# Batched A·Bᵀ kernel moved from pooled tiles to fixed buffers with hand-written semaphores, a fixed load/store order and a TensorE loop

A Trainium2 kernel in Tile, reviewed for correctness before it was run.

## The reference

~~~python
import numpy as np
def setup_inputs():
    batch, m, k, n = 16, 512, 512, 512
    return {
        "a": np.random.randn(batch, m, k).astype(np.float32),
        "b": np.random.randn(batch, n, k).astype(np.float32),
    }
def reference(a: np.ndarray, b: np.ndarray) -> np.ndarray:
    return np.matmul(a, b.transpose(0, 2, 1)).astype(np.float32)
import numpy as _np_drawn
_drawn = setup_inputs
def setup_inputs():
    _np_drawn.random.seed(41569602)
    return _drawn()
~~~

## The kernel before

This version passed the check below.

~~~python
from contextlib import ExitStack
import concourse.bass as bass
import concourse.tile as tile
from concourse import bass_utils, mybir
from concourse._compat import with_exitstack
from concourse.masks import make_identity
@with_exitstack
def kernel_body(
    ctx: ExitStack,
    tc: tile.TileContext,
    a: bass.AP,
    b: bass.AP,
    out: bass.AP,
):
    nc = tc.nc
    P = 128
    batch, M, K = a.shape
    _, N, _ = b.shape
    J = M // P
    KO = K // P
    HP = P // 2
    f32 = mybir.dt.float32
    bf16 = mybir.dt.bfloat16
    AHEAD = 3
    const = ctx.enter_context(tc.tile_pool(name="ident", bufs=1))
    ident = const.tile([P, P], bf16)
    make_identity(nc, ident)
    apool = ctx.enter_context(tc.tile_pool(name="a_pool", bufs=3))
    bpool = ctx.enter_context(tc.tile_pool(name="b_pool", bufs=3))
    hpool = ctx.enter_context(tc.tile_pool(name="h_pool", bufs=3))
    tpool = ctx.enter_context(tc.tile_pool(name="t_pool", bufs=2))
    opool = ctx.enter_context(tc.tile_pool(name="o_pool", bufs=6))
    tppool = ctx.enter_context(tc.tile_pool(name="tp_pool", bufs=4, space=bass.MemoryType.PSUM))
    ppool = ctx.enter_context(tc.tile_pool(name="p_pool", bufs=4, space=bass.MemoryType.PSUM))
    def load(u, split):
        a_sb = apool.tile([P, 2 * J, K], f32, tag="a")
        b_sb = bpool.tile([P, 2 * J, K], f32, tag="b")
        if split:
            for e in range(2):
                for dst, src in ((a_sb, a), (b_sb, b)):
                    nc.sync.dma_start(
                        dst[:, e * J:(e + 1) * J, :],
                        src[2 * u + e].rearrange("(p j) k -> p j k", j=J),
                    )
        else:
            for dst, src in ((a_sb, a), (b_sb, b)):
                nc.sync.dma_start(
                    dst[:],
                    src[2 * u:2 * u + 2].rearrange("e (p j) k -> (e p) j k", j=2 * J),
                )
        return a_sb, b_sb
    def halve(src, e, tag):
        half = hpool.tile([P, J, K], bf16, tag="h" + tag)
        nc.vector.tensor_copy(out=half[:], in_=src[:, e * J:(e + 1) * J, :])
        return half
    def turn_pair(halves, is_a):
        turned = tpool.tile([P, KO, 2 * J * P], bf16, tag="ta" if is_a else "tb")
        for ko in range(KO):
            tp = tppool.tile([P, 2 * J, P], bf16, tag="tp")
            for j in range(2 * J):
                nc.tensor.transpose(
                    tp[:, j, :], halves[j // J][:, j % J, ko * P:(ko + 1) * P], ident[:]
                )
            if is_a:
                for e in range(2):
                    nc.scalar.copy(
                        out=turned[:, ko, e * J * P:(e + 1) * J * P].rearrange(
                            "k (j p h) -> k j p h", j=J, h=2
                        ),
                        in_=tp[:, :, e * HP:(e + 1) * HP].rearrange("k (h j) p -> k j p h", h=2),
                    )
            else:
                nc.vector.tensor_copy(
                    out=turned[:, ko, :], in_=tp[:].rearrange("k j p -> k (j p)")
                )
        return turned
    def turn_single(half, is_a):
        turned = tpool.tile([P, KO, J * P], bf16, tag="ta" if is_a else "tb")
        copy = nc.scalar.copy if is_a else nc.vector.tensor_copy
        for ko in range(0, KO, 2):
            tp = tppool.tile([P, 2, J * P], bf16, tag="tp")
            for h in range(2):
                for j in range(J):
                    nc.tensor.transpose(
                        tp[:, h, j * P:(j + 1) * P],
                        half[:, j, (ko + h) * P:(ko + h + 1) * P],
                        ident[:],
                    )
            copy(out=turned[:, ko:ko + 2, :], in_=tp[:])
        return turned
    def multiply(aT, bT, groups):
        o_sb = opool.tile([P, J, N], f32, tag="o")
        for j in range(J):
            ps = ppool.tile([P, N], f32, tag="p")
            for ko in range(KO):
                nc.tensor.matmul(
                    ps[:], aT(ko, j), bT(ko), start=(ko == 0), stop=(ko == KO - 1)
                )
            nc.scalar.copy(
                out=o_sb[:, j, :].rearrange("m (p j) -> m p j", j=groups),
                in_=ps[:].rearrange("m (j p) -> m p j", j=groups),
            )
        return o_sb
    def store(i, o_sb):
        nc.sync.dma_start(out[i].rearrange("(p j) n -> p j n", j=J), o_sb[:])
    pairs = batch // 2
    loaded = {}
    with tc.manual_schedule():
        for u in range(AHEAD):
            loaded[u] = load(u, u == pairs - 1)
        for u in range(pairs):
            a_sb, b_sb = loaded.pop(u)
            if u < pairs - 1:
                a_h = [halve(a_sb, e, "a") for e in range(2)]
                b_h = [halve(b_sb, e, "b") for e in range(2)]
                aT = turn_pair(a_h, True)
                bT = turn_pair(b_h, False)
                for e in range(2):
                    o_sb = multiply(
                        lambda ko, j: aT[:, ko, (e * J + j) * P:(e * J + j + 1) * P],
                        lambda ko: bT[:, ko, :].rearrange("k (j p) -> k j p", j=2 * J)[
                            :, :, e * HP:(e + 1) * HP
                        ],
                        2 * J,
                    )
                    store(2 * u + e, o_sb)
            else:
                for e in range(2):
                    a_h = halve(a_sb, e, "a")
                    b_h = halve(b_sb, e, "b")
                    aT = turn_single(a_h, True)
                    bT = turn_single(b_h, False)
                    o_sb = multiply(
                        lambda ko, j: aT[:, ko, j * P:(j + 1) * P],
                        lambda ko: bT[:, ko, :],
                        J,
                    )
                    store(2 * u + e, o_sb)
            if u + AHEAD < pairs:
                loaded[u + AHEAD] = load(u + AHEAD, u + AHEAD == pairs - 1)
_INS = ['a', 'b']
_OUTS = [((16, 512, 512), 'float32')]
def kernel(**inputs):
    import numpy as _np
    import concourse.bacc as _bacc
    import concourse.tile as _tile
    from concourse import mybir as _mybir
    from concourse.bass_utils import run_bass_kernel_spmd as _run
    nc = _bacc.Bacc("TRN2", target_bir_lowering=False, num_devices=1)
    arrays, args = {}, []
    for name in _INS:
        a = _np.ascontiguousarray(inputs[name])
        if a.dtype.kind in "iu":
            a = a.astype(_np.int64)
        arrays[f"in_{name}_dram"] = a
        args.append(nc.dram_tensor(f"in_{name}_dram", a.shape, _mybir.dt.from_np(a.dtype), kind="ExternalInput").ap())
    for i, (shape, dtype) in enumerate(_OUTS):
        dt = _mybir.dt.from_np(_np.dtype(dtype))
        args.append(nc.dram_tensor(f"out_{i}_dram", shape, dt, kind="ExternalOutput").ap())
    with _tile.TileContext(nc) as tc:
        kernel_body(tc, *args)
    r = _run(nc, [arrays], core_ids=[0])
    got = tuple(r.results[0][f"out_{i}_dram"] for i in range(len(_OUTS)))
    return got[0]
~~~

## The change

The kernel computes sixteen 512×512 products a·bᵀ, two batches at a time, by casting to bf16, transposing both operands on TensorE and multiplying into PSUM. The rewrite replaces Tile's pools and generated synchronisation with fixed SBUF and PSUM buffers inside one critical section, with each engine's stream and semaphores written out. Seven load slots and seven output slots are driven by a fixed `ORDER` of DMAs on the sync queue. TensorE runs an eight-trip loop whose constant waits work because each wait subtracts what it consumed.

~~~diff
--- before.py
+++ after.py
@@ -18,127 +18,171 @@
     _, N, _ = b.shape
     J = M // P
     KO = K // P
     HP = P // 2
+    pairs = batch // 2
     f32 = mybir.dt.float32
     bf16 = mybir.dt.bfloat16
-    AHEAD = 3
-    const = ctx.enter_context(tc.tile_pool(name="ident", bufs=1))
-    ident = const.tile([P, P], bf16)
-    make_identity(nc, ident)
-    apool = ctx.enter_context(tc.tile_pool(name="a_pool", bufs=3))
-    bpool = ctx.enter_context(tc.tile_pool(name="b_pool", bufs=3))
-    hpool = ctx.enter_context(tc.tile_pool(name="h_pool", bufs=3))
-    tpool = ctx.enter_context(tc.tile_pool(name="t_pool", bufs=2))
-    opool = ctx.enter_context(tc.tile_pool(name="o_pool", bufs=6))
-    tppool = ctx.enter_context(tc.tile_pool(name="tp_pool", bufs=4, space=bass.MemoryType.PSUM))
-    ppool = ctx.enter_context(tc.tile_pool(name="p_pool", bufs=4, space=bass.MemoryType.PSUM))
-    def load(u, split):
-        a_sb = apool.tile([P, 2 * J, K], f32, tag="a")
-        b_sb = bpool.tile([P, 2 * J, K], f32, tag="b")
-        if split:
-            for e in range(2):
-                for dst, src in ((a_sb, a), (b_sb, b)):
-                    nc.sync.dma_start(
-                        dst[:, e * J:(e + 1) * J, :],
-                        src[2 * u + e].rearrange("(p j) k -> p j k", j=J),
-                    )
-        else:
-            for dst, src in ((a_sb, a), (b_sb, b)):
+    NL = 7
+    NO = 7
+    ORDER = "LLLLLLSLLSLSSLSLLLSLSSLLSSSSSSSS"
+    def sbuf(name, shape, dtype):
+        return ctx.enter_context(nc.sbuf_tensor(name, shape, dtype))
+    def sem(name):
+        return tc.alloc_semaphore(name)
+    with tc.tile_critical(no_gpsimd_drain=True):
+        ident = sbuf("ident", [P, P], bf16)
+        zero = sbuf("zero", [P, P], f32)
+        ld = [sbuf(f"ld{i}", [P, 2 * J, K], f32) for i in range(NL)]
+        ha = sbuf("ha", [P, 2 * J, K], bf16)
+        hb = sbuf("hb", [P, 2 * J, K], bf16)
+        ta = sbuf("ta", [P, KO, 2 * J * P], bf16)
+        tb = sbuf("tb", [P, KO, 2 * J * P], bf16)
+        ob = [sbuf(f"ob{i}", [P, J, N], f32) for i in range(NO)]
+        tp = ctx.enter_context(nc.psum_tensor("tp", [P, 4, 2 * J, P], bf16))
+        ps = ctx.enter_context(nc.psum_tensor("ps", [P, 4, N], f32))
+        s_set = sem("s_set")
+        s_warm = sem("s_warm")
+        s_ld = [sem(f"s_ld{i}") for i in range(NL)]
+        s_ld0 = sem("s_ld0_second")
+        s_st = [sem(f"s_st{i}") for i in range(NO)]
+        s_half = sem("s_half")
+        s_ca = sem("s_ca")
+        s_cb = sem("s_cb")
+        s_ta = sem("s_ta")
+        s_tb = sem("s_tb")
+        s_ea = sem("s_ea")
+        s_eb = sem("s_eb")
+        s_mm = sem("s_mm")
+        s_pv = sem("s_pv")
+        s_out = sem("s_out")
+        nc.gpsimd.memset(ident[:], 0.0).then_inc(s_set, 1)
+        nc.gpsimd.wait_ge(s_set, 1)
+        nc.gpsimd.affine_select(
+            out=ident[:], in_=ident[:], compare_op=mybir.AluOpType.not_equal, fill=1.0,
+            base=0, pattern=[[-1, P]], channel_multiplier=1,
+        ).then_inc(s_set, 1)
+        nc.gpsimd.memset(zero[:], 0.0).then_inc(s_set, 1)
+        n_ld = n_st = 0
+        for what in ORDER:
+            if what == "L":
+                u, slot = n_ld // 2, n_ld % NL
+                src = (a if n_ld % 2 == 0 else b)[2 * u:2 * u + 2].rearrange(
+                    "e (p j) k -> (e p) j k", j=2 * J
+                )
+                if n_ld >= NL:
+                    v = (n_ld - NL) // 2
+                    if (n_ld - NL) % 2 == 0:
+                        nc.sync.wait_ge(s_half, 2 * v + 2)
+                    else:
+                        nc.sync.wait_ge(s_tb, KO * v + 1)
+                if n_ld == 0:
+                    nc.sync.dma_start(ld[0][:, :J, :], src[:, :J, :]).then_inc(s_ld[0], 16)
+                    nc.sync.dma_start(ld[0][:, J:, :], src[:, J:, :]).then_inc(s_ld0, 16)
+                else:
+                    nc.sync.dma_start(ld[slot][:], src).then_inc(s_ld[slot], 16)
+                n_ld += 1
+            else:
+                slot = n_st % NO
+                if n_st == 0:
+                    nc.sync.wait_ge(s_warm, 16)
+                nc.sync.wait_ge(s_out, n_st + 1)
                 nc.sync.dma_start(
-                    dst[:],
-                    src[2 * u:2 * u + 2].rearrange("e (p j) k -> (e p) j k", j=2 * J),
-                )
-        return a_sb, b_sb
-    def halve(src, e, tag):
-        half = hpool.tile([P, J, K], bf16, tag="h" + tag)
-        nc.vector.tensor_copy(out=half[:], in_=src[:, e * J:(e + 1) * J, :])
-        return half
-    def turn_pair(halves, is_a):
-        turned = tpool.tile([P, KO, 2 * J * P], bf16, tag="ta" if is_a else "tb")
-        for ko in range(KO):
-            tp = tppool.tile([P, 2 * J, P], bf16, tag="tp")
-            for j in range(2 * J):
-                nc.tensor.transpose(
-                    tp[:, j, :], halves[j // J][:, j % J, ko * P:(ko + 1) * P], ident[:]
-                )
-            if is_a:
+                    out[n_st].rearrange("(p j) n -> p j n", j=J), ob[slot][:]
+                ).then_inc(s_st[slot], 16)
+                n_st += 1
+        for n in range(batch - NO, batch):
+            nc.sync.wait_ge(s_st[n % NO], 16 * (n // NO + 1))
+        for u in range(pairs):
+            for x, (h, s_c, s_t) in enumerate(((ha, s_ca, s_ta), (hb, s_cb, s_tb))):
+                n = 2 * u + x
+                landed = 16 * (n // NL + 1)
+                nc.vector.wait_ge(s_ld[n % NL], landed)
+                if u:
+                    nc.vector.wait_ge(s_t, KO * u)
+                nc.vector.tensor_copy(
+                    out=h[:, :J, :], in_=ld[n % NL][:, :J, :]
+                ).then_inc(s_half, 1)
+                if n == 0:
+                    nc.vector.wait_ge(s_ld0, 16)
+                nc.vector.tensor_copy(
+                    out=h[:, J:, :], in_=ld[n % NL][:, J:, :]
+                ).then_inc(s_c, 1)
+            for ko in range(KO):
+                nc.vector.wait_ge(s_tb, KO * u + ko + 1)
+                nc.vector.tensor_copy(
+                    out=tb[:, ko, :],
+                    in_=tp[:, (2 * ko + 1) % 4].rearrange("k j p -> k (j p)"),
+                ).then_inc(s_eb, 1)
+        nc.scalar.wait_ge(s_set, 3)
+        nc.scalar.wait_ge(s_ld0, 16)
+        nc.scalar.dma_start(
+            out[0].rearrange("(p j) n -> p j n", j=J)[:, 0, :P], zero[:]
+        ).then_inc(s_warm, 16)
+        for u in range(pairs):
+            for ko in range(KO):
+                nc.scalar.wait_ge(s_ta, KO * u + ko + 1)
                 for e in range(2):
-                    nc.scalar.copy(
-                        out=turned[:, ko, e * J * P:(e + 1) * J * P].rearrange(
+                    c = nc.scalar.copy(
+                        out=ta[:, ko, e * J * P:(e + 1) * J * P].rearrange(
                             "k (j p h) -> k j p h", j=J, h=2
                         ),
-                        in_=tp[:, :, e * HP:(e + 1) * HP].rearrange("k (h j) p -> k j p h", h=2),
+                        in_=tp[:, (2 * ko) % 4, :, e * HP:(e + 1) * HP].rearrange(
+                            "k (h j) p -> k j p h", h=2
+                        ),
                     )
-            else:
-                nc.vector.tensor_copy(
-                    out=turned[:, ko, :], in_=tp[:].rearrange("k j p -> k (j p)")
-                )
-        return turned
-    def turn_single(half, is_a):
-        turned = tpool.tile([P, KO, J * P], bf16, tag="ta" if is_a else "tb")
-        copy = nc.scalar.copy if is_a else nc.vector.tensor_copy
-        for ko in range(0, KO, 2):
-            tp = tppool.tile([P, 2, J * P], bf16, tag="tp")
-            for h in range(2):
+                c.then_inc(s_ea, 1)
+            for e in range(2):
+                i = 2 * u + e
+                if i >= NO:
+                    nc.scalar.wait_ge(s_st[i % NO], 16 * (i // NO))
                 for j in range(J):
-                    nc.tensor.transpose(
-                        tp[:, h, j * P:(j + 1) * P],
-                        half[:, j, (ko + h) * P:(ko + h + 1) * P],
-                        ident[:],
+                    nc.scalar.wait_ge(s_mm, J * i + j + 1)
+                    c = nc.scalar.copy(
+                        out=ob[i % NO][:, j, :].rearrange("m (p j) -> m p j", j=2 * J),
+                        in_=ps[:, j, :].rearrange("m (j p) -> m p j", j=2 * J),
                     )
-            copy(out=turned[:, ko:ko + 2, :], in_=tp[:])
-        return turned
-    def multiply(aT, bT, groups):
-        o_sb = opool.tile([P, J, N], f32, tag="o")
-        for j in range(J):
-            ps = ppool.tile([P, N], f32, tag="p")
+                    if j == J - 1:
+                        c.then_inc(s_out, 1)
+                    elif e == 0 or j == 0:
+                        c.then_inc(s_pv, 1)
+        def take(s, n):
+            nc.tensor.wait_ge(s, n).then_inc(s, -n)
+        nc.tensor.wait_ge(s_set, 2)
+        with nc.Fori(
+            0, pairs, engines=[nc.tensor.engine], head_slot={nc.tensor.engine: 0}
+        ):
             for ko in range(KO):
-                nc.tensor.matmul(
-                    ps[:], aT(ko, j), bT(ko), start=(ko == 0), stop=(ko == KO - 1)
-                )
-            nc.scalar.copy(
-                out=o_sb[:, j, :].rearrange("m (p j) -> m p j", j=groups),
-                in_=ps[:].rearrange("m (j p) -> m p j", j=groups),
-            )
-        return o_sb
-    def store(i, o_sb):
-        nc.sync.dma_start(out[i].rearrange("(p j) n -> p j n", j=J), o_sb[:])
-    pairs = batch // 2
-    loaded = {}
-    with tc.manual_schedule():
-        for u in range(AHEAD):
-            loaded[u] = load(u, u == pairs - 1)
-        for u in range(pairs):
-            a_sb, b_sb = loaded.pop(u)
-            if u < pairs - 1:
-                a_h = [halve(a_sb, e, "a") for e in range(2)]
-                b_h = [halve(b_sb, e, "b") for e in range(2)]
-                aT = turn_pair(a_h, True)
-                bT = turn_pair(b_h, False)
-                for e in range(2):
-                    o_sb = multiply(
-                        lambda ko, j: aT[:, ko, (e * J + j) * P:(e * J + j + 1) * P],
-                        lambda ko: bT[:, ko, :].rearrange("k (j p) -> k j p", j=2 * J)[
-                            :, :, e * HP:(e + 1) * HP
-                        ],
-                        2 * J,
-                    )
-                    store(2 * u + e, o_sb)
-            else:
-                for e in range(2):
-                    a_h = halve(a_sb, e, "a")
-                    b_h = halve(b_sb, e, "b")
-                    aT = turn_single(a_h, True)
-                    bT = turn_single(b_h, False)
-                    o_sb = multiply(
-                        lambda ko, j: aT[:, ko, j * P:(j + 1) * P],
-                        lambda ko: bT[:, ko, :],
-                        J,
-                    )
-                    store(2 * u + e, o_sb)
-            if u + AHEAD < pairs:
-                loaded[u + AHEAD] = load(u + AHEAD, u + AHEAD == pairs - 1)
+                for x, (h, s_c, s_t, s_e) in enumerate(
+                    ((ha, s_ca, s_ta, s_ea), (hb, s_cb, s_tb, s_eb))
+                ):
+                    if ko == 0:
+                        take(s_c, 1)
+                    if ko >= 2:
+                        take(s_e, 1)
+                    for j in range(2 * J):
+                        t = nc.tensor.transpose(
+                            tp[:, (2 * ko + x) % 4, j, :], h[:, j, ko * P:(ko + 1) * P],
+                            ident[:],
+                        )
+                    t.then_inc(s_t, 1)
+            take(s_ea, 2)
+            take(s_eb, 2)
+            for e in range(2):
+                for j in range(J):
+                    if e == 1:
+                        take(s_pv, 1)
+                    for ko in range(KO):
+                        t = nc.tensor.matmul(
+                            ps[:, j, :],
+                            ta[:, ko, (e * J + j) * P:(e * J + j + 1) * P],
+                            tb[:, ko, :].rearrange("k (j p) -> k j p", j=2 * J)[
+                                :, :, e * HP:(e + 1) * HP
+                            ],
+                            start=(ko == 0),
+                            stop=(ko == KO - 1),
+                        )
+                    t.then_inc(s_mm, 1)
 _INS = ['a', 'b']
 _OUTS = [((16, 512, 512), 'float32')]
 def kernel(**inputs):
     import numpy as _np
~~~

## The check

The check is the build for the chip, then a run in the instruction-level simulator with its race detector on. The run must end, and the outputs must be finite and agree with the reference within bounds. The ways it can end:

A. it passes
B. a data race: two accesses to the same memory (SBUF, PSUM or DRAM) that nothing orders, a PSUM bank conflict among them
C. a semaphore race: a wait that different increments can meet, or an increment or clear that is not ordered with a wait and can change what the wait sees
D. deadlock or hang: instructions wait on each other for ever, whether the build finds the cycle, the simulator stops, or the run times out
E. NaN or inf turns up in an output or on the way
F. wrong values: finite, but they differ from the reference by more than the check allows
G. a read of memory that was never written or still holds another tile's data, or an access out of bounds
H. the build refuses the kernel: no space, an operand or instruction that the hardware rules do not allow, or a check of the builder such as low-precision accumulation
I. the chip stops the program with an error

## The review, before the run

**Space.** SBUF per partition holds seven `ld` at 16 KiB, `ha`/`hb`/`ta`/`tb` at 8 KiB each, seven `ob` at 8 KiB, and 768 B for `ident` and `zero`. That is 205,568 B, 512 B above the old pools and below the roughly 208 KiB usable. `tp` and `ps` take 8 KiB each, so all eight PSUM banks are used, with one bank per leading index.

**Load slots.** `ORDER` holds 16 L and 16 S. Load n replaces load n−7.
- An `a` slot waits for `s_half >= 2*v+2`, which is b's first cast. That cast follows both `a` casts on VectorE, so in-order completion covers the second-half read, which itself increments only `s_ca`.
- A `b` slot waits for `s_tb >= KO*v+1`. That transpose follows `take(s_cb, 1)`, hence both `b` casts.
- `s_ld` thresholds are 16, 32 and 48. No two loads are in flight on one semaphore, and the split load 0 has its own `s_ld0`.

**Halves.** `ha` and `hb` are rewritten after `wait_ge(s_t, KO * u)`, when all earlier transposes are done. TensorE reads them after `take(s_ca/s_cb, 1)`.

**`tp` banks.** The index `(2*ko+x)%4` gives a banks 0,2,0,2 and b banks 1,3,1,3. Trips ko=2 and ko=3 each take one evacuation. `take(s_ea, 2)` and `take(s_eb, 2)` drain the rest before the matmuls and before the next trip. Takes are 1+1+2 = 4 against four increments. VectorE and ScalarE read only banks TensorE has left.

**`ta`/`tb`.** They are overwritten only after a transpose of the new pair has completed. TensorE issues that transpose after the old pair's matmuls.

**`ps` banks.** `s_pv` rises for e=0, j=0..2 and for e=1, j=0, which is four against four takes. The fourth take guards bank 3: e=1, j=0 is evacuated after e=0, j=3 on ScalarE. TensorE can issue e=1, j=0..2 before that take, so there is no cycle. The next pair's e=0 matmuls have no take of their own. They follow `take(s_ea, 2)`, and ScalarE's ko=3 copy comes after all of the previous e=1 evacuations.

**Outputs.** `ob` reuse waits for `s_st[i % NO] >= 16*(i//NO)`. Store n waits for `s_out >= n+1`. The final waits reach 32 on slots 2–6 and 48 on slots 0–1, so every store is covered. The zero DMA into `out[0]` is ordered before store 0 by `s_warm`.

**Deadlock.** Pair 3 needs L6/L7 behind S0; pair 4 needs L9 behind S2/S3; pair 5 needs L10/L11 behind S4; pair 6 needs L13 behind S5; pair 7 needs L14/L15 behind S6/S7. Each store needs only an earlier pair. ScalarE at i=15 needs S8, which is behind L15 and therefore needs only pair 4's casts. No cycle exists.

**Identity.** The in-place `affine_select` waits for the memset. TensorE waits for `s_set >= 2`, and the three increments come in order from one engine.

**Layout and numerics.** ta column j·128+2p+h is row 8p+4h+j = 4m+j with m = 2p+h, matching the store view. The last pair now uses this same, already proven path. Transposes are bf16 into bf16, and each accumulation has its own bank and its own `start`.

**Least trust.** `nc.tensor.wait_ge(s, n).then_inc(s, -n)`. For `s_ea`, `s_eb` and `s_pv`, the subtraction is not ordered with the producer's next increment; ScalarE may raise `s_ea` to 2 before TensorE subtracts 1. Each has one incrementing engine and one waiting engine, so the k-th unit taken is always the k-th increment and the order of add and subtract does not matter. `s_ca` and `s_cb` never exceed 1. Semaphores watched by other engines (`s_half`, `s_ta`, `s_tb`, `s_mm`, `s_out`) are never decremented. What remains is a strict detector, or a builder that refuses the negative count or the one-engine loop.

Chances: A 73%, B 5%, C 9%, D 4%, E 1%, F 2%, G 1%, H 4%, I 1%.

Forecast: A.

## The result

The version passed the check. It also gave the right result on a Trainium2 chip.

## Why

The run ended with correct values, and the race detector raised nothing. The riskiest places hold as follows.

**Consuming waits.** TensorE runs a real loop whose waits use the same constants in every trip, and `nc.tensor.wait_ge(s, n).then_inc(s, -n)` takes units away.
- Only `s_ca`, `s_cb`, `s_ea`, `s_eb` and `s_pv` are taken. Each has one raising engine, and TensorE alone waits on it.
- Each trip raises 1, 1, 4, 4 and 4 units, and takes 1, 1, 1+1+2, 1+1+2 and 4.
- `s_ta`, `s_tb` and `s_mm` are watched by other engines with growing thresholds and are never lowered.
- Had `s_tb` been taken as well, SyncE's `nc.sync.wait_ge(s_tb, KO * v + 1)` could miss its value and hang (not run).

**The `s_pv` balance.** `elif e == 0 or j == 0` gives three units from e=0 and one from e=1.
- Without `or j == 0`, trip 0 has three units for four takes. In code order, TensorE stops at the take before the e=1, j=3 matmuls. ScalarE stops at its e=1, j=3 wait, `nc.scalar.wait_ge(s_mm, J * i + j + 1)`. TensorE waits for ScalarE's unit, and ScalarE waits for TensorE's matmul (not run).
- With a unit at every j below 3, six are raised for four taken. The next trip's first two takes could then pass early, and matmuls could enter `ps` banks still being read (not run).

**`ps` across trips.** The e=0 matmuls have no take of their own. `take(s_ea, 2)` orders them, because ScalarE makes its ko=3 copy of the new pair after all evacuations of the old one.

**`ta`, `tb` and the halves.** ScalarE and VectorE overwrite `ta` and `tb` only once a transpose of the new pair is complete. The Trainium skill ("TensorE: Matmul & The Clock Gate") says matmuls complete in program order, so the old pair's matmuls are done by then. `nc.vector.wait_ge(s_t, KO * u)` protects `ha` and `hb`, and also keeps `s_ca` and `s_cb` at 1 or below.

**Load slots.** `nc.sync.wait_ge(s_half, 2 * v + 2)` waits for the first cast of b, which follows both casts of a. With `2 * v + 1`, the second cast of a could still be reading the slot (not run).

**The split first load.** Its halves are in flight together on `s_ld[0]` and `s_ld0`. The Trainium skill ("DMA: Bandwidth & Descriptors") warns that two DMAs in flight on one semaphore can meet a threshold before the first has landed. Two semaphores avoid this, and they keep load 7's threshold at 32.

**DMA order on SyncE.** No load sits behind a store that needs it. Loads 14 and 15 come after store 7, which needs pair 3, and before store 8, which needs pair 4. Had they been placed after store 14, SyncE would wait for `s_out` of pair 7 ahead of the loads that feed pair 7, which is a hang (not run).

**The early zero write.** The ScalarE DMA writes part of `out[0]`. `nc.sync.wait_ge(s_warm, 16)` puts store 0 after it. Without that wait, two writes to the same DRAM would be unordered (not run).

**Numbers.** Column 2p+h of block j carries row 8p+4h+j = 4(2p+h)+j, which is the row the store view expects.

No run leaves a part out, so the evidence does not show that each wait is needed. Nor does it show how the race detector models a negative increment beyond accepting this use.

## On a chip

A simulator pass leaves open whether the chip's own timing would expose an ordering gap. The Trainium skill ("PSUM — Partial Sum Buffer") says that the hardware does not arbitrate two engines on one bank and quadrant, so the semaphores must keep them apart. The right result on a Trainium2 chip supports this for the runs made; nothing shown covers the chip's handling of the negative increment apart from that result.

## The review in hindsight

The forecast was right. The deciding step was the treatment of `take`: "Each has one incrementing engine and one waiting engine, so the k-th unit taken is always the k-th increment". Together with the per-trip counts of takes and increments, it closed the likeliest fault.

Two steps were thinner than they read. The order of add against subtract was argued, but not the order of a subtract against TensorE's next wait on the same semaphore. If a subtract landed late, that wait could pass on a unit already taken. The wait and subtract are written as one chained statement on one engine; the review should have said so.

The deadlock walk says that store 8 "therefore needs only pair 4's casts". That is true of load 15's own wait, `s_half >= 10`. Store 8 itself also waits for `s_out >= 9`, which is pair 4's e=0 evacuation. The conclusion stands, because pair 4 does not depend on output 15.

## What to carry to other kernels

When an unrolled schedule becomes a loop with constant waits that subtract, check for every subtracted semaphore that one engine raises it, one engine waits on it, and raises equal takes in each trip. Leave any semaphore that any engine compares with a growing threshold undiminished. For a hand-written DMA order on one queue, check that no load stands behind a store whose data depends on that load. Give each DMA in flight its own semaphore, unless every wait is for all of them together.
